# Two-layer gated linear attention, Hyena convolution and gated FFN forward pass

A Trainium2 kernel in raw Bass, and a series of changes to it. Each change is traced through the code, then its result is given.

Each of the two layers walks 25 input-projection slots, then output, FFN and down-projection units, with weights split into a rounded part and a remainder so that three matmul passes are summed in PSUM. During the slots the engines also run attention steps for four heads and a Hyena long convolution: token transposes, a forward transform, a product with the filter spectrum, an inverse transform and a gating. The scalar engine rounds weights and copies PSUM, the vector engine does elementwise work, Pool forms remainders and exponents, and the sync queue loads weight units. Each engine runs its own in-order program. Named `Signal` counters, which grow by a fixed amount per layer, order the engines; several scratch buffers such as `u_tok`, `prod` and `sq` share bytes from `xs_at` on.

## The inputs

The reference program's inputs, by name, type and shape:

~~~text
x_prompt: float32 [1, 256, 1024]
x_sample: float32 [1, 256, 1024]
norm_mix: float32 [2, 1024]
w_in: float32 [2, 1024, 3104]
gla_wg_f: float32 [2, 16, 256]
gla_bg_f: float32 [2, 256]
gla_wg_b: float32 [2, 16, 256]
gla_bg_b: float32 [2, 256]
gla_norm: float32 [2, 128]
hy_conv_w: float32 [2, 3, 1536]
hy_conv_b: float32 [2, 1536]
hy_w1: float32 [2, 17, 64]
hy_b1: float32 [2, 64]
hy_freq1: float32 [2, 64]
hy_w2: float32 [2, 64, 64]
hy_b2: float32 [2, 64]
hy_freq2: float32 [2, 64]
hy_w3: float32 [2, 64, 2048]
hy_skip: float32 [2, 2, 512]
hy_norm: float32 [2, 512]
w_out: float32 [2, 1024, 1024]
norm_ffn: float32 [2, 1024]
w_gate: float32 [2, 1024, 2816]
w_up: float32 [2, 1024, 2816]
w_down: float32 [2, 2816, 1024]
norm_final: float32 [1024]
~~~

## The kernel

This version passes the check below. Parts that the changes do not touch are left out, as marked.

~~~python
import math
from contextlib import ExitStack
import numpy as np
import concourse.bass as bass
from concourse import mybir
F32 = mybir.dt.float32
F32R = mybir.dt.float32r
U8 = mybir.dt.uint8
ALU = mybir.AluOpType
ACT = mybir.ActivationFunctionType
P = 128
D_MODEL, SEQ, NSEQ, DEPTH = 1024, 256, 2, 2
TOK = SEQ * NSEQ
HEADS, DK, DV, RANK, TEMP = 4, 64, 128, 16, 16.0
HY, ORDERS = 512, 2
EMB, FFN_HY = 17, 64
D_FF = 2816
EPS = 1e-6
KT = D_MODEL // P
FT = D_FF // P
CT = HY // P
TT = TOK // P
HALF = D_MODEL // 2
U_GLR = 0
U_OUT = 25
U_FFN = U_OUT + KT
U_DOWN = U_FFN + 2 * FT
UNITS = U_DOWN + FT
RING, RAW = 3, 2
KINDS = (("glr", 0), ("q", 0), ("q", 1), ("k", 0), ("k", 1), ("v", 0), ("hv", 0), ("hv", 1), ("hv", 2), ("hv", 3),
         ("v", 1), ("x1", 0), ("x1", 1), ("x1", 2), ("x1", 3), ("v", 2), ("v", 3),
         ("x2", 0), ("x2", 1), ("x2", 2), ("x2", 3), ("r", 0), ("r", 1), ("r", 2), ("r", 3))
BRANCH = {"hv": 0, "x1": CT, "x2": 2 * CT}
EVACS = [sum(k in ("v", "r") for k, _ in KINDS[:t + 1]) for t in range(U_OUT)]
CONVS = [sum(k in BRANCH for k, _ in KINDS[:t + 1]) for t in range(U_OUT)]
GROUP = 3
OUT_BANKS = ((2, 3), (4, 5), (0, 1), (6, 7))
DOWN_BANKS = ((6, 7), (0, 1), (2, 3), (4, 5))
START_BANKS = ((0, 1), (2, 3), (6, 7), (4, 5))
FREE_BANKS = (0, 1, 6, 7)
LEVELS = (128, 64, 32, 16, 8, 4, 2, 1)
MASKED = (16, 8, 4, 2, 1)
BLOCK = 64
NEAR = 2 * MASKED[0]
STEPS = ((0,), (1, 2), (3, 4, 5), (6, 7))
STEP_OF = (0, 1, 1, 2, 2, 2, 3, 3)
PUTS = (0, 0, 0, 6)
FACT = 6
LA, FB = 2, 4
V_AT = {(7, 0): 0, (11, 1): 1, (16, 0): 2, (17, 0): 3}
T_AT = {(10, 0): 0, (12, 0): 1, (16, 1): 2, (19, 1): 3}
D_AT = {(10, 1): 0, (11, 0): 1, (15, 0): 2, (15, 1): 3, (18, 1): 4, (19, 0): 5, (21, 0): 6, (21, 1): 7}
B_AT = {(13, 0): 0, (14, 1): 1, (17, 1): 2, (18, 0): 3, (20, 0): 4, (20, 1): 5, (22, 1): 6, (23, 0): 7}
W3_AT = {(5, 0): (0, 0), (5, 1): (0, 1), (7, 1): (1, 0), (8, 0): (1, 1)}
S_AT = ({(6, 0): (0, 2), (6, 1): (2, 4), (8, 1): (4, 6), (9, 0): (6, 8)},
        {(0, 1): (0, 2), (1, 1): (2, 4), (2, 1): (4, 6), (3, 1): (6, 8)})
C_CW = 0
C_CB = C_CW + 3 * 12
C_GN = C_CB + 12
C_BG = C_GN + 1
C_HN = C_BG + HEADS
# ... lines 62 to 65 left out
C_Z = C_F2 + 1
C_MISC = C_Z + HEADS * P
# ... lines 68 to 70 left out
N_PAR = C_W3 + ORDERS * HY
SKIP_ROW = 64
K_ID = 0
K_FEAT = K_ID + P + P // 2
K_DFT = K_FEAT + SEQ
K_INV = K_DFT + 4 * 2 * P
K_WIN = K_INV + 4 * P
N_CST = K_WIN + 2 * HY
COMPS = 4
F_NET1, F_NET2, F_W3A, F_W3B = 5, 8, 11, 14
def aside(g):
    n = g % UNITS
    if n in (U_FFN, U_FFN + 1):
        return n - U_FFN
    return n if n < 2 and g >= UNITS else None
RINGED = [g for g in range(DEPTH * UNITS) if aside(g) is None]
PLACE = {g: i for i, g in enumerate(RINGED)}
class Signal:
    def __init__(self, sem, per_layer):
        self.sem, self.per_layer = sem, per_layer
    def at(self, L, n):
        return L * self.per_layer + n
class Steps:
    def __init__(self, sem):
        self.sem, self.n = sem, 0
    def next(self):
        self.n += 1
        return self.n
def build(nc, x_d, units_d, par_d, cst_d, mask_d, gain_d, y_d):
    with ExitStack() as ctx:
        base = (nc.sbuf_base + 63) // 64 * 64
        place = [base]
        def sb(name, cols, dt=F32, at=None):
            size = cols * (1 if dt == U8 else 4)
            off = at
            if at is None:
                off = place[0]
                place[0] += (size + 31) // 32 * 32
            return nc.alloc_sbuf_tensor_at(name, [P, cols], dt, offset=off)
        def sem(name):
            return ctx.enter_context(nc.semaphore(name))
# ... lines 112 to 127 left out
        oss = sb("oss", HEADS * TT)
        u_tok = sb("u_tok", 2 * HY, at=xs_at)[:, :].rearrange("p (t c) -> p t c", t=2)
        prod = sb("prod", 2 * HY, at=xs_at + 8 * HY)[:, :].rearrange("p (r c) -> p r c", r=2)
        sq = sb("sq", 2 * D_MODEL, at=xs_at)[:, :].rearrange("p (s c t) -> p s c t", s=NSEQ, c=CT)
        sg = sb("sg", 2 * TOK, at=xs_at)[:, :].rearrange("p (r t) -> p r t", r=2)
        hid = sb("hid", 2 * TOK, at=xs_at + 8 * TOK)[:, :].rearrange("p (r t) -> p r t", r=2)
        place[0] += (base - place[0]) % 256
        mix = place[0]
        g12 = sb("g12", 2 * HEADS * TOK)
        g1 = g12[:, 0:HEADS * TOK].rearrange("p (h t) -> p h t", h=HEADS)
        g2 = g12[:, HEADS * TOK:2 * HEADS * TOK].rearrange("p (h t) -> p h t", h=HEADS)
        w_aside = sb("w_aside", 4 * 1024, F32R, at=mix)[:, :].rearrange("p (r v c) -> p r v c", r=2, v=2)
        cum_at = place[0]
# ... lines 141 to 177 left out
        u_seq = u.rearrange("p c (s t) -> p c s t", s=NSEQ)
        ident = cst[:, K_ID:K_ID + P]
        feat = cst[0:EMB, K_FEAT:K_FEAT + SEQ]
        skip_sel = cst[:, K_ID + SKIP_ROW:K_ID + SKIP_ROW + P]
        dft = cst[:, K_DFT:K_INV].rearrange("p (f k c) -> p f k c", f=COMPS, k=2)
        inv = cst[:, K_INV:K_WIN].rearrange("p (f t) -> p f t", f=4)
        even_odd = ((prod[:, 0], prod[:, 1]), (spec[:, 0], spec[:, 1]))
        win = cst[:, K_WIN:N_CST].rearrange("p (t c) -> p t c", t=2)
        ps = ctx.enter_context(nc.psum_tensor("ps", [P, 8, TOK], F32))
        def w_tile(g, part):
            r = aside(g)
            return (w_hi, w_lo)[part][:, PLACE[g] % RING] if r is None else w_aside[:, r, part]
        def net_bank(L, n):
            return 6 + n if L == 0 else n
        def w3_bank(L, n):
            return 6 + n % 2 if L == 0 else FREE_BANKS[n]
        def norm_banks(b):
            return START_BANKS if b == 0 else OUT_BANKS if b % 2 else DOWN_BANKS
# ... lines 196 to 214 left out
        hy_inv = Signal(sem("s_hy_inv"), 1)
        hy_rms = Signal(sem("s_hy_rms"), 1)
        osq = Signal(sem("s_osq"), 4)
        osum = Signal(sem("s_osum"), 4)
        o_ms = Signal(sem("s_o_ms"), 1)
        o_rms = Signal(sem("s_o_rms"), 1)
        o_inv = Signal(sem("s_o_inv"), 1)
        osc = Signal(sem("s_osc"), 4)
        otp = Signal(sem("s_otp"), 4)
        normed = Signal(sem("s_normed"), 8)
        ahi = Signal(sem("s_ahi"), 8)
        alo = Signal(sem("s_alo"), 8)
        glrt = Signal(sem("s_glrt"), 1)
# ... lines 228 to 256 left out
        oc = Signal(sem("s_oc"), 4)
        utp = Signal(sem("s_utp"), 8)
        utc = Signal(sem("s_utc"), 8)
        ufp = Signal(sem("s_ufp"), 8)
        prd = Signal(sem("s_prd"), 8)
        yfd = Signal(sem("s_yfd"), 8)
        folded = Signal(sem("s_folded"), 4)
        invp = Signal(sem("s_invp"), 8)
        gated = Signal(sem("s_gated"), 8)
        gate = Signal(sem("s_gate"), FT)
        hidn = Signal(sem("s_hidn"), FT)
        hhi = Signal(sem("s_hhi"), FT)
        hlo = Signal(sem("s_hlo"), FT)
        dve = Steps(sem("s_dve"))
        acs = Steps(sem("s_acs"))
        def lvl(h, l):
            return h * len(LEVELS) + l
        def level_cols(l):
            at = TT * NEAR * (l - STEPS[STEP_OF[l]][0])
            return slice(at, at + TT * NEAR)
        def pairs(h, s):
            first = g1[:, h]
            return bass.AP(first.tensor, first.offset,
                           [list(first.ap[0]), [2 * s, TOK // (2 * s)], [HEADS * TOK + s, 2], [1, s]])
        def step_at(n):
            return divmod(n, len(STEPS)) if 0 <= n < HEADS * len(STEPS) else None
        def split(t, s):
            return t.rearrange("p (n e s) -> p n e s", e=2, s=s)
        def half(n):
            return slice(HALF * n, HALF * n + HALF)
        def tok(tt):
            return slice(P * tt, P * tt + P)
# ... lines 289 to 291 left out
            def load_unit(g):
                if g >= RAW:
                    sp.wait_ge(s_lo, g - RAW + 1)
                sp.dma_start(w_raw[:, g % RAW], units_d[g]).then_inc(s_raw[g % RAW], 16)
# ... lines 296 to 325 left out
        def _(act):
            def hi_unit(g):
# ... lines 328 to 335 left out
                else:
                    act.wait_ge(pair.sem, pair.at(g // UNITS, 16))
                nc.scalar.activation(w_tile(g, 0), w_raw[:, g % RAW], ACT.Copy).then_inc(s_hi, 1)
            def x_square(b, tt):
                for n in range(2):
# ... lines 341 to 348 left out
            def x_root(b, tt):
                act.wait_ge(xpre.sem, xpre.at(b, tt + 1))
                act.wait_ge(xsq.sem, xsq.at(b, 2 * tt + 2))
                nc.scalar.activation(rs[:, tt:tt + 1], ss[:, 2 * tt + 1:2 * tt + 2], ACT.Sqrt,
                                     bias=rs[:, TT + tt:TT + tt + 1], scale=1.0 / D_MODEL).then_inc(xrt.sem, 1)
            def x_round(b, tt):
                for n in range(2):
# ... lines 356 to 359 left out
            def norm(b, nxt):
                if b:
                    hi_unit(nxt)
                x_square(b, 0)
                x_root(b, 0)
                if b:
                    hi_unit(nxt + 1)
                x_square(b, 1)
                x_root(b, 1)
                x_round(b, 0)
                if not b:
                    hi_unit(nxt)
                x_square(b, 2)
                x_root(b, 2)
                x_round(b, 1)
                x_square(b, 3)
                x_root(b, 3)
                x_round(b, 2)
                x_round(b, 3)
                if not b:
                    hi_unit(nxt + 1)
            def round_tile(L, n):
                act.wait_ge(normed.sem, normed.at(L, n + 1))
                dst, src = (mg_hi[:, n], silu_r[:, n]) if n < HEADS else (mh_hi[:, n - HEADS], u[:, 8 + n - HEADS])
                nc.scalar.activation(dst, src, ACT.Copy).then_inc(ahi.sem, 1)
            def sine_of(L, n, dst, rows):
                act.wait_ge(turned.sem, turned.at(L, n + 1))
                nc.scalar.activation(dst[0:rows, :], arg[0:rows, :], ACT.Sin).then_inc(sine.sem, 1)
            def filter_copy(L, a, b):
                for n in range(a, b):
                    act.wait_ge(kfp.sem, kfp.at(L, n + 1))
                    nc.scalar.activation(kf[:, n // COMPS, n % COMPS], ps[:, 6 + n % 2, :], ACT.Copy)\
                        .then_inc(kfc.sem, 1)
# ... lines 393 to 404 left out
            def shift_sums(L, h):
                act.wait_ge(scan.sem, scan.at(L, h + 1))
                b, c = (t[:, h].rearrange("p (s t) -> p s t", s=NSEQ) for t in (bt, cum))
                nc.scalar.activation(b[0:DK], c[0:DK], ACT.Copy)
                nc.scalar.activation(b[DK:P, :, 1:SEQ], c[DK:P, :, 0:SEQ - 1], ACT.Copy).then_inc(btd.sem, 1)
            def evacuate(L, t):
                kind, i = KINDS[t]
# ... lines 412 to 415 left out
                if kind == "glr":
                    nc.scalar.activation(glr_t[:, :], b, ACT.Copy).then_inc(glrt.sem, 1)
                elif kind == "v":
                    nc.scalar.activation(u[:, 8 + i], b, ACT.Copy).then_inc(evac.sem, 1)
                elif kind == "r":
                    if i == 0:
                        act.wait_ge(prd.sem, prd.at(L, 4))
                    nc.scalar.activation(silu_r[:, i], b, ACT.Silu).then_inc(evac.sem, 1)
                else:
# ... lines 425 to 429 left out
                    nc.scalar.activation(u[:, c], b, ACT.Identity, bias=par[:, C_CB + c:C_CB + c + 1],
                                         scale=par[:, C_CW + 12 + c:C_CW + 13 + c]).then_inc(mid.sem, 1)
            def factors(L, slot, late):
                hp = step_at(slot - 4)
                if hp:
                    for l in STEPS[hp[1]][2:] if late else STEPS[hp[1]][:2]:
# ... lines 436 to 441 left out
                        nc.scalar.activation(ps[:, FB + n % 2, :], ring[:, n % FACT], ACT.Exp,
                                             scale=1.0 / TEMP).then_inc(fact.sem, 1)
            def cross_level(L, h):
                act.wait_ge(pair.sem, pair.at(L, 4 * h + 1))
# ... lines 446 to 448 left out
                nc.scalar.activation(amat[:, 1, :, 1], ps[:, LA + 1, 0:SEQ].rearrange("p (s i) -> p s i", s=NSEQ),
                                     ACT.Copy).then_inc(cross.sem, 1)
            def big_levels(L, h):
                act.wait_ge(pair.sem, pair.at(L, 4 * h + 2))
# ... lines 453 to 471 left out
            def v_copy(L, h):
# ... lines 473 to 475 left out
                nc.scalar.activation(v_tok[:, h].rearrange("p t c -> p (t c)"), ps[:, 6 + h % 2, :],
                                     ACT.Copy).then_inc(vtc.sem, 1)
            def o_copy(L, h):
                act.wait_ge(op_.sem, op_.at(L, h + 1))
                if h + 1 < HEADS:
                    act.wait_ge(pair.sem, pair.at(L, 4 * h + 5))
                o = ps[:, LA:LA + 2, SEQ:2 * SEQ]
                nc.scalar.activation(v_tok[:, h].rearrange("p (b t) c -> p b (t c)", b=2), o, ACT.Copy).then_inc(oc.sem, 1)
                nc.scalar.activation(o, o, ACT.Square).then_inc(osq.sem, 1)
            def turn_copy(L, i):
                for t in range(2):
                    act.wait_ge(utp.sem, utp.at(L, 2 * i + t + 1))
                    nc.scalar.activation(u_tok[:, t], ps[:, 6 + t, :], ACT.Copy).then_inc(utc.sem, 1)
            def hyena_square(L, s):
                if s == 0:
                    act.wait_ge(gated.sem, gated.at(L, 6))
                    act.wait_ge(ufp.sem, ufp.at(L, 8))
                else:
                    act.wait_ge(gated.sem, gated.at(L, 8))
                nc.scalar.activation(sq[:, s], u[:, 8:12, SEQ * s:SEQ * s + SEQ], ACT.Square).then_inc(sqd.sem, 1)
            norm(0, 0)
            for L in range(DEPTH):
                for slot in range(U_OUT):
                    if L == 0 and (slot - 1, 1) in S_AT[L]:
                        filter_copy(L, *S_AT[L][slot - 1, 1])
                    factors(L, slot, False)
# ... lines 502 to 515 left out
                        if slot == 4 * h + 9:
                            o_copy(L, h)
                    if slot == 21:
                        act.wait_ge(o_ms.sem, o_ms.at(L, 1))
                        nc.scalar.activation(oss[:, :], oss[:, :], ACT.Sqrt).then_inc(o_rms.sem, 1)
                    if slot == 22:
                        act.wait_ge(o_inv.sem, o_inv.at(L, 1))
                        for h in range(HEADS):
                            for n in range(TT):
                                k = TT * h + n
                                last = nc.scalar.activation(v_tok[:, h, n], v_tok[:, h, n], ACT.Copy, scale=oss[:, k:k + 1])
                            last.then_inc(osc.sem, 1)
                        hyena_square(L, 0)
                    if slot == 24:
                        hyena_square(L, 1)
                        round_tile(L, 0)
                        round_tile(L, 1)
                    if (slot, 0) in V_AT:
# ... lines 534 to 567 left out
                for f in range(FT):
# ... lines 569 to 575 left out
                    act.wait_ge(hidn.sem, hidn.at(L, f + 1))
                    nc.scalar.activation(hid_hi[:, f], hid[:, f % 2], ACT.Copy).then_inc(hhi.sem, 1)
                    if L + 1 < DEPTH:
                        if f == F_NET1 + 1:
# ... lines 580 to 592 left out
        def _(pool):
            def lo_unit(g):
                if g >= DEPTH * UNITS:
                    return
                pool.wait_ge(s_hi, g + 1)
                nc.gpsimd.tensor_tensor(w_tile(g, 1), w_raw[:, g % RAW], w_tile(g, 0).bitcast(F32),
                                        ALU.subtract).then_inc(s_lo, 1)
            def rest_tile(L, n):
                pool.wait_ge(ahi.sem, ahi.at(L, n + 1))
                if n < HEADS:
                    lo, src, hi = mg_lo[:, n], silu_r[:, n], mg_hi[:, n]
                else:
                    lo, src, hi = mh_lo[:, n - HEADS], u[:, 8 + n - HEADS], mh_hi[:, n - HEADS]
                nc.gpsimd.tensor_tensor(lo, src, hi.bitcast(F32), ALU.subtract).then_inc(alo.sem, 1)
            def exponents(L, slot):
                hp = step_at(slot - 3)
                if not hp:
                    return
                h, p = hp
                if p == 0:
                    pool.wait_ge(btd.sem, btd.at(L, h + 1))
                for l in STEPS[p]:
                    s, n = LEVELS[l], lvl(h, l)
                    if n >= FACT:
                        old_h, old_l = divmod(n - FACT, len(LEVELS))
                        pool.wait_ge(pair.sem, pair.at(L, 4 * old_h + STEP_OF[old_l] + 1))
                    elif l == 4:
                        pool.wait_ge(zp.sem, zp.at(L, HEADS))
                    d, b = split(ring[:, n % FACT], s), split(bt[:, h], s)
                    m = cum[:, h, s - 1:TOK:2 * s].unsqueeze(2).to_broadcast([P, TOK // (2 * s), s])
                    nc.gpsimd.tensor_tensor(d[:, :, 0], m, b[:, :, 0], ALU.subtract)
                    nc.gpsimd.tensor_tensor(d[:, :, 1], b[:, :, 1], m, ALU.subtract).then_inc(expo.sem, 1)
            nc.gpsimd.memset(ones[:, :], 1.0).then_inc(s_ones, 1)
            lo_unit(0)
            lo_unit(1)
            for L in range(DEPTH):
                for slot in range(U_OUT):
                    exponents(L, slot)
                    lo_unit(L * UNITS + slot + 2)
                for h in range(HEADS):
                    rest_tile(L, h)
                lo_unit(L * UNITS + U_OUT + 2)
                lo_unit(L * UNITS + U_OUT + 3)
                rest_tile(L, 4)
                rest_tile(L, 5)
                lo_unit(L * UNITS + U_OUT + 4)
# ... lines 639 to 642 left out
                for f in range(FT):
                    g = L * UNITS + U_FFN + 2 * f
                    lo_unit(g + 2)
                    lo_unit(g + 3)
                    pool.wait_ge(hhi.sem, hhi.at(L, f + 1))
                    nc.gpsimd.tensor_tensor(hid_lo[:, f], hid[:, f % 2], hid_hi[:, f].bitcast(F32),
                                            ALU.subtract).then_inc(hlo.sem, 1)
                for f in range(2, FT + 2):
                    lo_unit(L * UNITS + U_DOWN + f)
        @block.vector
        def _(v):
            def x_add(b, tt):
                for n in range(2):
                    if n == 0:
                        v.wait_ge(outp.sem, outp.at(b - 1, tt + 1))
                    nc.vector.tensor_tensor(x[:, tt, half(n)], x[:, tt, half(n)], ps[:, norm_banks(b)[tt][n], :],
                                            ALU.add).then_inc(xres.sem, 1)
            def x_mean(b, tt):
                v.wait_ge(xsq.sem, xsq.at(b, 2 * tt + 1))
                nc.vector.tensor_scalar(rs[:, TT + tt:TT + tt + 1], ss[:, 2 * tt:2 * tt + 1], 1.0 / D_MODEL, EPS,
                                        ALU.mult, ALU.add).then_inc(xpre.sem, 1)
            def x_gain(b, tt):
                if tt == 0:
# ... lines 666 to 675 left out
            def x_diagonal(b, tt):
                v.wait_ge(xrt.sem, xrt.at(b, tt + 1))
                a = dve.next()
                nc.vector.reciprocal(rs[:, tt:tt + 1], rs[:, tt:tt + 1]).then_inc(dve.sem, 1)
                v.wait_ge(dve.sem, a)
                nc.vector.tensor_scalar(diag[:, tt % 2], ident, rs[:, tt:tt + 1], None, ALU.mult).then_inc(xdg.sem, 1)
            def x_scale(b, tt):
                v.wait_ge(xrt.sem, xrt.at(b, tt + 1))
                a = dve.next()
                nc.vector.reciprocal(rs[:, tt:tt + 1], rs[:, tt:tt + 1]).then_inc(dve.sem, 1)
                if tt == 0:
                    v.wait_ge(s_gain, 16 * (b + 1))
                v.wait_ge(dve.sem, a)
                for n in range(2):
                    nc.vector.scalar_tensor_tensor(out=x[:, tt, half(n)], in0=x[:, tt, half(n)],
                                                   scalar=rs[:, tt:tt + 1], in1=gain[:, half(n)], op0=ALU.mult,
                                                   op1=ALU.mult).then_inc(xsd.sem, 1)
            def x_rest(b, tt, n):
                v.wait_ge(xhi.sem, xhi.at(b, 2 * tt + n + 1))
                nc.vector.tensor_tensor(h_lo[:, 4 * n:4 * n + 4, tok(tt)],
                                        ps[:, norm_banks(b)[tt][n], :].rearrange("p (k t) -> p k t", k=4),
                                        h_hi[:, 4 * n:4 * n + 4, tok(tt)].bitcast(F32),
                                        ALU.subtract).then_inc(xlo.sem, 1)
            def norm(b):
                for tt in range(TT):
                    if b:
                        x_add(b, tt)
                    x_gain(b, tt)
                    x_mean(b, tt)
                    if tt == 1:
                        x_rest(b, 0, 0)
                    x_diagonal(b, tt)
                    if tt == 1:
                        x_rest(b, 0, 1)
                    if tt == 2:
                        x_rest(b, 1, 0)
                        x_rest(b, 1, 1)
                for tt in range(2, TT):
                    x_rest(b, tt, 0)
                    x_rest(b, tt, 1)
            def norm_final(b):
                for tt in range(TT):
                    x_add(b, tt)
                    x_mean(b, tt)
                    x_scale(b, tt)
            def reduce_turn(L, n, rows, bank, b, f):
                t = arg[0:rows, :]
                k = turn[0:rows, :]
                v.wait_ge(net.sem, net.at(L, n + 1))
                if n:
                    v.wait_ge(sine.sem, sine.at(L, n))
                a = dve.next()
                nc.vector.tensor_scalar(t, ps[0:rows, bank, 0:SEQ], par[0:rows, b:b + 1], par[0:rows, f:f + 1],
                                        ALU.add, ALU.mult).then_inc(dve.sem, 1)
                v.wait_ge(dve.sem, a)
                magic = 1.5 * 2.0 ** 23
                a = dve.next()
                nc.vector.tensor_scalar(k, t, 1.0 / (2 * math.pi), magic, ALU.mult, ALU.add).then_inc(dve.sem, 1)
                v.wait_ge(dve.sem, a)
                a = dve.next()
                nc.vector.tensor_scalar(k, k, -magic, None, ALU.add).then_inc(dve.sem, 1)
                v.wait_ge(dve.sem, a)
                for c in TURN_PARTS:
                    a = dve.next()
                    nc.vector.scalar_tensor_tensor(out=t, in0=k, scalar=-c, in1=t, op0=ALU.mult,
                                                   op1=ALU.add).then_inc(dve.sem, 1)
                    v.wait_ge(dve.sem, a)
                nc.vector.tensor_scalar(t, t, PI_BELOW, -PI_BELOW, ALU.min, ALU.max).then_inc(turned.sem, 1)
            def hidden_pair(L):
# ... lines 745 to 747 left out
                nc.vector.tensor_scalar(hid_b[FFN_HY:P, :], hid_a[FFN_HY:P, :], -1.0, None, ALU.mult)\
                    .then_inc(dve.sem, 1)
                v.wait_ge(dve.sem, a)
                nc.vector.memset(hid_a[FFN_HY:P, 0:1], 0.0).then_inc(hidab.sem, 1)
            def window(L, o, t):
                for k in range(2):
                    n = 2 * t + k
                    v.wait_ge(abp.sem, abp.at(L, 4 * o + n + 1))
                    nc.vector.tensor_tensor(ab[o][:, t, k], ps[:, w3_bank(L, n), :], win[:, t], ALU.mult)\
                        .then_inc(abw.sem, 1)
            def gate_parts(L):
                for h in range(HEADS):
                    v.wait_ge(zabs.sem, zabs.at(L, h + 1))
                    nc.vector.tensor_scalar(zneg[:, h], ps[:, 2 + h, :], par[:, C_BG + h:C_BG + h + 1], 0.0,
                                            ALU.add, ALU.min).then_inc(zmin.sem, 1)
                nc.vector.memset(bt.rearrange("p h (s t) -> p (h s) t", s=NSEQ)[DK:P, :, 0:1], 0.0)
            def evacuate(L, t):
# ... lines 765 to 782 left out
            def scaled(L, slot):
                hp = step_at(slot - 4)
                if not hp:
                    return
                h, p = hp
                if p == 0:
                    v.wait_ge(qk.sem, qk.at(L, 3 + h // 2))
                for l in STEPS[p]:
                    s, n = LEVELS[l], lvl(h, l)
                    v.wait_ge(fact.sem, fact.at(L, n + 1))
                    nc.vector.tensor_tensor(split(ring[:, n % FACT], s), pairs(h, s), split(ps[:, FB + n % 2, :], s),
                                            ALU.mult).then_inc(xld.sem, 1)
            def put_levels(L, slot):
                hp = step_at(slot - 5)
                if not hp or hp[1] < 2:
                    return
                h, p = hp
                v.wait_ge(pair.sem, pair.at(L, 4 * h + p + 1))
                if p == 2:
                    v.wait_ge(big.sem, big.at(L, h + 1))
                done = 10 * h + PUTS[p]
                for l in STEPS[p]:
                    for way in range(2):
                        if done:
                            v.wait_ge(put.sem, put.at(L, done))
                        nc.vector.copy_predicated(
                            near, mask[:, l - 3, way].unsqueeze(1).to_broadcast([P, TT, NEAR]),
                            ps[:, LA + way, level_cols(l)].rearrange("p (n c) -> p n c", n=TT))\
                            .then_inc(put.sem, 1)
                        done += 1
            def short_conv(L, t):
                kind, i = KINDS[t]
                if kind not in BRANCH:
                    return
                c = BRANCH[kind] + i
                b = ps[:, t % 2, :].rearrange("p (s t) -> p s t", s=NSEQ)
                v.wait_ge(mid.sem, mid.at(L, CONVS[t]))
                a = dve.next()
                nc.vector.scalar_tensor_tensor(out=u_seq[:, c, :, 1:SEQ], in0=b[:, :, 0:SEQ - 1],
                                               scalar=par[:, C_CW + c:C_CW + c + 1], in1=u_seq[:, c, :, 1:SEQ],
                                               op0=ALU.mult, op1=ALU.add).then_inc(dve.sem, 1)
                v.wait_ge(dve.sem, a)
                nc.vector.scalar_tensor_tensor(out=u_seq[:, c, :, 0:SEQ - 1], in0=b[:, :, 1:SEQ],
                                               scalar=par[:, C_CW + 24 + c:C_CW + 25 + c],
                                               in1=u_seq[:, c, :, 0:SEQ - 1],
                                               op0=ALU.mult, op1=ALU.add).then_inc(conv.sem, 1)
            def products(L, n):
                o, d = n // 4, n % 2
                ur, ui = ps[:, 6, :], ps[:, 7, :]
                kr, ki = kf[:, o, 2 * d], kf[:, o, 2 * d + 1]
                re, im = spec[:, 2 * d], spec[:, 2 * d + 1]
                v.wait_ge(ufp.sem, ufp.at(L, n + 1))
                if n:
                    v.wait_ge(yfd.sem, yfd.at(L, n))
                nc.vector.tensor_tensor(re, ur, kr, ALU.mult)
                nc.vector.tensor_tensor(prod[:, 0], ui, ki, ALU.mult)
                nc.vector.tensor_tensor(prod[:, 1], ur, ki, ALU.mult)
                nc.vector.tensor_tensor(im, ui, kr, ALU.mult).then_inc(prd.sem, 1)
                v.wait_ge(prd.sem, prd.at(L, n + 1))
                nc.vector.tensor_tensor(re, re, prod[:, 0], ALU.subtract)
                nc.vector.tensor_tensor(im, im, prod[:, 1], ALU.add).then_inc(yfd.sem, 1)
                if d:
                    v.wait_ge(yfd.sem, yfd.at(L, n + 1))
                    for c in range(2):
                        nc.vector.tensor_tensor(even_odd[0][c], spec[:, c], spec[:, 2 + c], ALU.add)
                    for c in range(2):
                        last = nc.vector.tensor_tensor(even_odd[1][c], spec[:, c], spec[:, 2 + c], ALU.subtract)
                    last.then_inc(folded.sem, 1)
            def gating(L, n):
                o, s, b = n // 4, n // 2 % 2, n % 2
                v.wait_ge(conv.sem, conv.at(L, CONVS[KINDS.index((("x1", "x2")[o], 2 * b + 1))]))
                v.wait_ge(invp.sem, invp.at(L, n + 1))
                z = u[:, 4 * (o + 1) + 2 * b:4 * (o + 1) + 2 * b + 2, SEQ * s:SEQ * s + SEQ]
                z = z.rearrange("p c (t e) -> p c t e", e=2)
                nc.vector.tensor_tensor(z, ps[:, 6 + b, :].rearrange("p (c e t) -> p c t e", c=2, e=2), z, ALU.mult)\
                    .then_inc(gated.sem, 1)
            def o_sum(L, h):
                v.wait_ge(osq.sem, osq.at(L, h + 1))
                nc.vector.tensor_reduce(oss[:, TT * h:TT * h + TT].rearrange("p (b t) -> p b t", b=2),
                                        ps[:, LA:LA + 2, SEQ:2 * SEQ].rearrange("p b (t c) -> p b t c", t=2),
                                        mybir.AxisListType.X, ALU.add).then_inc(osum.sem, 1)
            def o_gate(L, h):
                v.wait_ge(otp.sem, otp.at(L, h + 1))
                v.wait_ge(evac.sem, evac.at(L, EVACS[U_OUT - HEADS + h]))
                nc.vector.scalar_tensor_tensor(out=silu_r[:, h], in0=ps[:, 2 + h, :], scalar=par[:, C_GN:C_GN + 1],
                                               in1=silu_r[:, h], op0=ALU.mult, op1=ALU.mult).then_inc(normed.sem, 1)
            norm(0)
            v.wait_ge(s_mask, 16)
# ... lines 871 to 873 left out
            for L in range(DEPTH):
                for slot in range(U_OUT):
                    if L == 0 and slot == 0:
                        reduce_turn(L, 0, FFN_HY, net_bank(L, 0), C_B1, C_F1)
                    if L == 0 and slot == 2:
                        reduce_turn(L, 1, P, net_bank(L, 1), C_B2, C_F2)
                    if L == 0 and (slot - 1, 1) in W3_AT:
                        window(L, *W3_AT[slot - 1, 1])
                    if (slot - 1, 1) in D_AT:
                        products(L, D_AT[slot - 1, 1])
                    if slot:
                        short_conv(L, slot - 1)
                    if (slot - 1, 1) in B_AT:
                        gating(L, B_AT[slot - 1, 1])
                    put_levels(L, slot)
                    scaled(L, slot)
                    if slot == 1:
                        gate_parts(L)
                    if slot == 2:
                        gate_sums(L, 0)
                    if KINDS[slot][0] in ("q", "k"):
                        evacuate(L, slot)
                    if slot in (2, 4, 5):
# ... lines 897 to 900 left out
                        if slot == 5:
                            v.wait_ge(s_dft, 16)
                        window(L, *W3_AT[slot, 0])
                    for h in range(HEADS):
                        if slot == 4 * h + 9:
                            o_sum(L, h)
                    if slot == 21:
                        v.wait_ge(osum.sem, osum.at(L, HEADS))
                        nc.vector.tensor_scalar(oss[:, :], oss[:, :], 1.0 / DV, EPS, ALU.mult, ALU.add)\
                            .then_inc(o_ms.sem, 1)
                    if slot == 22:
                        v.wait_ge(o_rms.sem, o_rms.at(L, 1))
                        nc.vector.reciprocal(oss[:, :], oss[:, :]).then_inc(o_inv.sem, 1)
                    if slot == 24:
                        o_gate(L, 0)
                        o_gate(L, 1)
                        o_gate(L, 2)
                    if (slot, 0) in D_AT:
                        products(L, D_AT[slot, 0])
                    if (slot, 0) in B_AT:
                        gating(L, B_AT[slot, 0])
                o_gate(L, 3)
                v.wait_ge(stat.sem, stat.at(L, 2))
                nc.vector.tensor_scalar(rstd, ps[:, 6, :], 1.0 / HY, EPS, ALU.mult, ALU.add).then_inc(hy_ms.sem, 1)
                v.wait_ge(hy_ms.sem, hy_ms.at(L, 1))
                nc.vector.reciprocal(rstd, rstd).then_inc(hy_inv.sem, 1)
                v.wait_ge(hy_rms.sem, hy_rms.at(L, 1))
                for c in range(CT):
                    nc.vector.scalar_tensor_tensor(out=u[:, 8 + c], in0=u[:, 8 + c],
                                                   scalar=par[:, C_HN + c:C_HN + c + 1], in1=rstd,
                                                   op0=ALU.mult, op1=ALU.mult).then_inc(normed.sem, 1)
                norm(2 * L + 1)
                for f in range(FT):
# ... lines 934 to 958 left out
        def _(pe):
            def passes(out, g, k, act_hi, act_lo, start, stop):
                hi, lo = (w_tile(g, part)[:, P * k:P * k + P] for part in range(2))
                nc.tensor.matmul(out, hi, act_hi, start=start, stop=False)
                nc.tensor.matmul(out, hi, act_lo, start=False, stop=False)
                return nc.tensor.matmul(out, lo, act_hi, start=False, stop=stop)
# ... lines 965 to 992 left out
            def net_one(L):
                pe.wait_ge(s_par, 16 * (L + 1))
                nc.tensor.matmul(ps[0:FFN_HY, net_bank(L, 0), 0:SEQ], par[0:EMB, C_W1:C_W1 + FFN_HY], feat, start=True,
                                 stop=True).then_inc(net.sem, 1)
            def net_two(L):
                pe.wait_ge(sine.sem, sine.at(L, 1))
                nc.tensor.matmul(ps[:, net_bank(L, 1), 0:SEQ], par[0:FFN_HY, C_W2:C_W2 + P], hid1[0:FFN_HY, :],
                                 start=True, stop=True).then_inc(net.sem, 1)
# ... lines 1001 to 1086 left out
            def turn_v(L, h):
# ... lines 1088 to 1091 left out
                if h in (1, 2):
                    pe.wait_ge(prd.sem, prd.at(L, 2 * h))
                if h == 3:
                    pe.wait_ge(utc.sem, utc.at(L, 6))
# ... lines 1096 to 1109 left out
            def turn_o(L, h):
                pe.wait_ge(osc.sem, osc.at(L, h + 1))
                for n in range(TT):
                    last = nc.tensor.transpose(ps[:, 2 + h, P * n:P * n + P], v_tok[:, h, n], ident)
                last.then_inc(otp.sem, 1)
            def turn_tokens(L, i):
                o, s = divmod(i, 2)
                if i < 2:
                    pe.wait_ge(conv.sem, conv.at(L, CT))
                    pe.wait_ge(vtc.sem, vtc.at(L, i + 1))
                    pe.wait_ge(kfc.sem, kfc.at(L, 8))
                else:
                    pe.wait_ge(gated.sem, gated.at(L, 2 * s + 2))
                    pe.wait_ge(vtc.sem, vtc.at(L, HEADS if s else 3))
                if i:
                    pe.wait_ge(prd.sem, prd.at(L, 2 * i))
                for t in range(2):
                    for c in range(CT):
                        last = nc.tensor.transpose(ps[:, 6 + t, P * c:P * c + P],
                                                   u[:, 4 * o + c, SEQ * s + P * t:SEQ * s + P * t + P], ident)
                    last.then_inc(utp.sem, 1)
            def spectrum(L, n):
                i, d = divmod(n, 2)
                if d:
                    pe.wait_ge(prd.sem, prd.at(L, n))
                else:
                    pe.wait_ge(utc.sem, utc.at(L, 2 * i + 2))
                    if i:
                        pe.wait_ge(gated.sem, gated.at(L, 2 * i))
                for f in range(2):
                    for t in range(2):
                        last = nc.tensor.matmul(ps[:, 6 + f, :], dft[:, 2 * d + f, t], u_tok[:, t],
                                                start=t == 0, stop=t == 1)
                last.then_inc(ufp.sem, 1)
            def back(L, n):
                i, b = divmod(n, 2)
                pe.wait_ge(folded.sem, folded.at(L, i + 1))
                if i < 3:
                    pe.wait_ge(utc.sem, utc.at(L, 2 * i + 4))
                if i == 1:
                    pe.wait_ge(vtc.sem, vtc.at(L, HEADS))
                for c in range(2):
                    for e in range(2):
                        for f in range(2):
                            last = nc.tensor.matmul(ps[:, 6 + b, SEQ * c + P * e:SEQ * c + P * e + P],
                                                    even_odd[e][f][:, P * (2 * b + c):P * (2 * b + c) + P],
                                                    inv[:, 2 * e + f], start=f == 0, stop=f == 1)
                last.then_inc(invp.sem, 1)
            def sum_square(L, s):
                pe.wait_ge(sqd.sem, sqd.at(L, s + 1))
                pe.wait_ge(gated.sem, gated.at(L, 7))
                for c in range(CT):
                    last = nc.tensor.matmul(ps[:, 6, SEQ * s:SEQ * s + SEQ], ones[:, :], sq[:, s, c],
                                            start=c == 0, stop=c == CT - 1)
                last.then_inc(stat.sem, 1)
            def side(L, slot, at):
# ... lines 1166 to 1183 left out
                if (slot, at) in V_AT:
                    turn_v(L, V_AT[slot, at])
                if (slot, at) in T_AT:
                    turn_tokens(L, T_AT[slot, at])
                if (slot, at) in D_AT:
                    spectrum(L, D_AT[slot, at])
                if (slot, at) in B_AT:
                    back(L, B_AT[slot, at])
                if (slot, at) == (23, 0):
                    turn_o(L, 2)
                    turn_o(L, 3)
                if (slot, at) == (23, 1):
                    if L == 0:
                        pe.wait_ge(s_ones, 1)
# ... lines 1198 to 1318 left out
TURN_PARTS = (6.28125, 0.0019350051879882812, 3.019916050561733e-07)
PI_BELOW = 3.1415925
def constants():
    t = np.arange(SEQ)
    n = 2 * SEQ
    def angle(f):
        return np.pi * ((t[:, None] * (2 * f[None, :] + 1)) % (2 * n)) / n
    f = np.arange(P)
    g = SEQ - 1 - f
    dft = np.stack([np.cos(angle(f)), -np.sin(angle(f)), np.cos(angle(g)), np.sin(angle(g))])
    back = np.stack([dft[c, e::2].T for e in range(2) for c in range(2)]) * 2.0 / n
    dft = dft.reshape(COMPS, 2, P, P).transpose(2, 0, 1, 3).reshape(P, -1)
    back = back.transpose(1, 0, 2).reshape(P, -1)
    pos = np.linspace(0.0, 1.0, SEQ, dtype=np.float32)
    w = (np.float32(2.0 * math.pi / SEQ) * np.arange(SEQ, dtype=np.float32))[:, None]
    bands = np.linspace(1e-4, 7.0, 8, dtype=np.float32)
    feats = np.concatenate([pos[:, None], np.cos(bands * w), -np.sin(bands * w)], axis=-1)
# ... lines 1336 to 1348 left out
def columns(v):
    return v.reshape(-1, P).T
def pack_units(a, L):
    def tiles(w):
        return w.reshape(KT, P, -1, P).transpose(2, 1, 0, 3).reshape(-1, P, KT * P)
    w_in = a["w_in"][L]
    first = {"q": 0, "k": 256, "v": 512, "r": 1024, "hv": 1568, "x1": 2080, "x2": 2592}
    cols = [np.tile(w_in[:, 1536:1568], (1, 4)) if kind == "glr" else w_in[:, first[kind] + P * i:first[kind] + P * i + P]
# ... lines 1357 to 1386 left out
def kernel(**inputs):
# ... lines 1388 to 1402 left out
    args = [nc.dram_tensor(n, v.shape, mybir.dt.from_np(v.dtype), kind="ExternalInput").ap()
            for n, v in arrays.items()]
    y = nc.dram_tensor("out_y", (TT, P, D_MODEL), F32, kind="ExternalOutput").ap()
# ... lines 1406 to 1410 left out
~~~

## The check

Each version is built for the chip and then run in the instruction-level simulator with its race detector on. The run must end, and the outputs must be finite and agree with the reference within bounds. A version can fail by a data race (a PSUM bank conflict among them), a semaphore race, a deadlock, NaN or inf, wrong values, a read of memory that it has not written, or a refusal by the build. The simulator fills memory that was never written with NaN and refuses most reads of bytes that still belong to an earlier tile.

## Change 1, to the kernel above

~~~diff
--- before.py
+++ after.py
@@ -50,7 +50,8 @@
 V_AT = {(7, 0): 0, (11, 1): 1, (16, 0): 2, (17, 0): 3}
 T_AT = {(10, 0): 0, (12, 0): 1, (16, 1): 2, (19, 1): 3}
 D_AT = {(10, 1): 0, (11, 0): 1, (15, 0): 2, (15, 1): 3, (18, 1): 4, (19, 0): 5, (21, 0): 6, (21, 1): 7}
-B_AT = {(13, 0): 0, (14, 1): 1, (17, 1): 2, (18, 0): 3, (20, 0): 4, (20, 1): 5, (22, 1): 6, (23, 0): 7}
+B_AT = {(13, 0): (0,), (14, 1): (1,), (17, 1): (2,), (18, 0): (3,), (20, 1): (4, 5), (23, 0): (6, 7)}
+SUMS_AT = {11: 0, 12: 1, 15: 2, 16: 3, 19: 4, 20: 5, 21: 6, 22: 7}
 W3_AT = {(5, 0): (0, 0), (5, 1): (0, 1), (7, 1): (1, 0), (8, 0): (1, 1)}
 S_AT = ({(6, 0): (0, 2), (6, 1): (2, 4), (8, 1): (4, 6), (9, 0): (6, 8)},
         {(0, 1): (0, 2), (1, 1): (2, 4), (2, 1): (4, 6), (3, 1): (6, 8)})
@@ -838,6 +839,9 @@
                 nc.vector.tensor_tensor(prod[:, 0], ui, ki, ALU.mult)
                 nc.vector.tensor_tensor(prod[:, 1], ur, ki, ALU.mult)
                 nc.vector.tensor_tensor(im, ui, kr, ALU.mult).then_inc(prd.sem, 1)
+            def spectrum_sums(L, n):
+                d = n % 2
+                re, im = spec[:, 2 * d], spec[:, 2 * d + 1]
                 v.wait_ge(prd.sem, prd.at(L, n + 1))
                 nc.vector.tensor_tensor(re, re, prod[:, 0], ALU.subtract)
                 nc.vector.tensor_tensor(im, im, prod[:, 1], ALU.add).then_inc(yfd.sem, 1)
@@ -879,14 +883,23 @@
                         reduce_turn(L, 1, P, net_bank(L, 1), C_B2, C_F2)
                     if L == 0 and (slot - 1, 1) in W3_AT:
                         window(L, *W3_AT[slot - 1, 1])
+                    if slot == 21:
+                        v.wait_ge(osum.sem, osum.at(L, HEADS))
+                        nc.vector.tensor_scalar(oss[:, :], oss[:, :], 1.0 / DV, EPS, ALU.mult, ALU.add)\
+                            .then_inc(o_ms.sem, 1)
+                    if slot == 22:
+                        v.wait_ge(o_rms.sem, o_rms.at(L, 1))
+                        nc.vector.reciprocal(oss[:, :], oss[:, :]).then_inc(o_inv.sem, 1)
                     if (slot - 1, 1) in D_AT:
                         products(L, D_AT[slot - 1, 1])
                     if slot:
                         short_conv(L, slot - 1)
-                    if (slot - 1, 1) in B_AT:
-                        gating(L, B_AT[slot - 1, 1])
+                    for n in B_AT.get((slot - 1, 1), ()):
+                        gating(L, n)
                     put_levels(L, slot)
                     scaled(L, slot)
+                    if slot in SUMS_AT and (slot, 0) not in D_AT:
+                        spectrum_sums(L, SUMS_AT[slot])
                     if slot == 1:
                         gate_parts(L)
                     if slot == 2:
@@ -904,21 +917,18 @@
                     for h in range(HEADS):
                         if slot == 4 * h + 9:
                             o_sum(L, h)
-                    if slot == 21:
-                        v.wait_ge(osum.sem, osum.at(L, HEADS))
-                        nc.vector.tensor_scalar(oss[:, :], oss[:, :], 1.0 / DV, EPS, ALU.mult, ALU.add)\
-                            .then_inc(o_ms.sem, 1)
-                    if slot == 22:
-                        v.wait_ge(o_rms.sem, o_rms.at(L, 1))
-                        nc.vector.reciprocal(oss[:, :], oss[:, :]).then_inc(o_inv.sem, 1)
                     if slot == 24:
                         o_gate(L, 0)
                         o_gate(L, 1)
                         o_gate(L, 2)
-                    if (slot, 0) in D_AT:
+                    if slot in SUMS_AT and (slot, 0) in D_AT:
+                        if slot in (11, 19):
+                            spectrum_sums(L, SUMS_AT[slot])
                         products(L, D_AT[slot, 0])
-                    if (slot, 0) in B_AT:
-                        gating(L, B_AT[slot, 0])
+                        if slot in (15, 21):
+                            spectrum_sums(L, SUMS_AT[slot])
+                    for n in B_AT.get((slot, 0), ()):
+                        gating(L, n)
                 o_gate(L, 3)
                 v.wait_ge(stat.sem, stat.at(L, 2))
                 nc.vector.tensor_scalar(rstd, ps[:, 6, :], 1.0 / HY, EPS, ALU.mult, ALU.add).then_inc(hy_ms.sem, 1)
@@ -1187,8 +1197,8 @@
                     turn_tokens(L, T_AT[slot, at])
                 if (slot, at) in D_AT:
                     spectrum(L, D_AT[slot, at])
-                if (slot, at) in B_AT:
-                    back(L, B_AT[slot, at])
+                for n in B_AT.get((slot, at), ()):
+                    back(L, n)
                 if (slot, at) == (23, 0):
                     turn_o(L, 2)
                     turn_o(L, 3)
~~~

The vector engine's re/im combination is split from `products` into `spectrum_sums`, scheduled by `SUMS_AT`, the `B_AT` entries are grouped, and the `oss` scaling and reciprocal move nearer the start of slots 21 and 22. Two things are to be checked: whether each `spectrum_sums` runs between its own `products` and the next, and whether all increments that the moved `osum` wait needs can arrive before it.

`D_AT` and `SUMS_AT` fix this vector order. Slot 11 runs `products` 0, sums 0, `products` 1, and slot 12 runs sums 1. Slots 15 and 16 run `products` 2 and 3, each followed by its sums in the same slot. Slots 19 and 20 repeat the first pattern with 4 and 5, and slots 21 and 22 the second with 6 and 7. Each `spectrum_sums(n)` therefore stands between `products(n)` and the next one's wait on `yfd`, and that place holds.

`osum` is raised only by `o_sum`, on the vector engine itself, where `slot == 4 * h + 9`: slots 9, 13, 17 and 21. The moved `v.wait_ge(osum.sem, osum.at(L, HEADS))` asks for 4 in layer 0 and stands at the start of slot 21, ahead of the loop that calls `o_sum(0, 3)`.

On arrival `s_osum` holds 3. The fourth increment lies behind the wait in the same in-order program, so it never comes. `o_ms` is then never raised, the scalar engine stops at `act.wait_ge(o_ms.sem, o_ms.at(L, 1))`, and Pool's `lo_unit` starves on `s_hi`: a deadlock.

Verdict: it deadlocks.

Result: the version deadlocked.

~~~text
DeadlockException: Deadlock detected!
simulate(): machine quiescent with 56 timeline(s) still parked — deadlock:
  core 0 I-160: parked on SemWait { wait: SyncWait { sync_type: semaphore, id: 115, ant_name: Some("s_lo"), wait_mode: sem_ge_imm, wait_value: Some(25), wait_reg: None }, receive_overhead_ns: 0 }
  core 0 I-2386: parked on SemWait { wait: SyncWait { sync_type: semaphore, id: 114, ant_name: Some("s_hi"), wait_mode: sem_ge_imm, wait_value: Some(25), wait_reg: None }, receive_overhead_ns: 35 }
  core 0 I-2388: parked on DeviceAcquire { device: Engine { engine: Pool, component: WAIT_STAGE }, role: OTHER, parts: DeviceParts { mask: 65535, mode: 0 } }
  core 0 I-2390: parked on DeviceAcquire { device: Engine { engine: Pool, component: WAIT_STAGE }, role: OTHER, parts: DeviceParts { mask: 65535, mode: 0 } }
[cut]
~~~

## Change 2, to the kernel above

~~~diff
--- before.py
+++ after.py
@@ -74,7 +74,7 @@
 K_FEAT = K_ID + P + P // 2
 K_DFT = K_FEAT + SEQ
 K_INV = K_DFT + 4 * 2 * P
-K_WIN = K_INV + 4 * P
+K_WIN = K_INV + 4 * SEQ
 N_CST = K_WIN + 2 * HY
 COMPS = 4
 F_NET1, F_NET2, F_W3A, F_W3B = 5, 8, 11, 14
@@ -181,7 +181,6 @@
         skip_sel = cst[:, K_ID + SKIP_ROW:K_ID + SKIP_ROW + P]
         dft = cst[:, K_DFT:K_INV].rearrange("p (f k c) -> p f k c", f=COMPS, k=2)
         inv = cst[:, K_INV:K_WIN].rearrange("p (f t) -> p f t", f=4)
-        even_odd = ((prod[:, 0], prod[:, 1]), (spec[:, 0], spec[:, 1]))
         win = cst[:, K_WIN:N_CST].rearrange("p (t c) -> p t c", t=2)
         ps = ctx.enter_context(nc.psum_tensor("ps", [P, 8, TOK], F32))
         def w_tile(g, part):
@@ -260,7 +259,6 @@
         ufp = Signal(sem("s_ufp"), 8)
         prd = Signal(sem("s_prd"), 8)
         yfd = Signal(sem("s_yfd"), 8)
-        folded = Signal(sem("s_folded"), 4)
         invp = Signal(sem("s_invp"), 8)
         gated = Signal(sem("s_gated"), 8)
         gate = Signal(sem("s_gate"), FT)
@@ -492,6 +490,7 @@
                     act.wait_ge(ufp.sem, ufp.at(L, 8))
                 else:
                     act.wait_ge(gated.sem, gated.at(L, 8))
+                    act.wait_ge(yfd.sem, yfd.at(L, 8))
                 nc.scalar.activation(sq[:, s], u[:, 8:12, SEQ * s:SEQ * s + SEQ], ACT.Square).then_inc(sqd.sem, 1)
             norm(0, 0)
             for L in range(DEPTH):
@@ -622,13 +621,23 @@
                     m = cum[:, h, s - 1:TOK:2 * s].unsqueeze(2).to_broadcast([P, TOK // (2 * s), s])
                     nc.gpsimd.tensor_tensor(d[:, :, 0], m, b[:, :, 0], ALU.subtract)
                     nc.gpsimd.tensor_tensor(d[:, :, 1], b[:, :, 1], m, ALU.subtract).then_inc(expo.sem, 1)
+            def sums(L, n):
+                pool.wait_ge(prd.sem, prd.at(L, n + 1))
+                d = n % 2
+                re, im = spec[:, 2 * d], spec[:, 2 * d + 1]
+                nc.gpsimd.tensor_tensor(re, re, prod[:, 0], ALU.subtract)
+                nc.gpsimd.tensor_tensor(im, im, prod[:, 1], ALU.add).then_inc(yfd.sem, 1)
             nc.gpsimd.memset(ones[:, :], 1.0).then_inc(s_ones, 1)
             lo_unit(0)
             lo_unit(1)
             for L in range(DEPTH):
                 for slot in range(U_OUT):
+                    if (slot - 1, 1) in D_AT:
+                        sums(L, D_AT[slot - 1, 1])
                     exponents(L, slot)
                     lo_unit(L * UNITS + slot + 2)
+                    if (slot, 0) in D_AT:
+                        sums(L, D_AT[slot, 0])
                 for h in range(HEADS):
                     rest_tile(L, h)
                 lo_unit(L * UNITS + U_OUT + 2)
@@ -830,31 +839,19 @@
                 o, d = n // 4, n % 2
                 ur, ui = ps[:, 6, :], ps[:, 7, :]
                 kr, ki = kf[:, o, 2 * d], kf[:, o, 2 * d + 1]
-                re, im = spec[:, 2 * d], spec[:, 2 * d + 1]
                 v.wait_ge(ufp.sem, ufp.at(L, n + 1))
                 if n:
                     v.wait_ge(yfd.sem, yfd.at(L, n))
-                nc.vector.tensor_tensor(re, ur, kr, ALU.mult)
+                nc.vector.tensor_tensor(spec[:, 2 * d], ur, kr, ALU.mult)
                 nc.vector.tensor_tensor(prod[:, 0], ui, ki, ALU.mult)
                 nc.vector.tensor_tensor(prod[:, 1], ur, ki, ALU.mult)
-                nc.vector.tensor_tensor(im, ui, kr, ALU.mult).then_inc(prd.sem, 1)
-                v.wait_ge(prd.sem, prd.at(L, n + 1))
-                nc.vector.tensor_tensor(re, re, prod[:, 0], ALU.subtract)
-                nc.vector.tensor_tensor(im, im, prod[:, 1], ALU.add).then_inc(yfd.sem, 1)
-                if d:
-                    v.wait_ge(yfd.sem, yfd.at(L, n + 1))
-                    for c in range(2):
-                        nc.vector.tensor_tensor(even_odd[0][c], spec[:, c], spec[:, 2 + c], ALU.add)
-                    for c in range(2):
-                        last = nc.vector.tensor_tensor(even_odd[1][c], spec[:, c], spec[:, 2 + c], ALU.subtract)
-                    last.then_inc(folded.sem, 1)
+                nc.vector.tensor_tensor(spec[:, 2 * d + 1], ui, kr, ALU.mult).then_inc(prd.sem, 1)
             def gating(L, n):
                 o, s, b = n // 4, n // 2 % 2, n % 2
                 v.wait_ge(conv.sem, conv.at(L, CONVS[KINDS.index((("x1", "x2")[o], 2 * b + 1))]))
                 v.wait_ge(invp.sem, invp.at(L, n + 1))
                 z = u[:, 4 * (o + 1) + 2 * b:4 * (o + 1) + 2 * b + 2, SEQ * s:SEQ * s + SEQ]
-                z = z.rearrange("p c (t e) -> p c t e", e=2)
-                nc.vector.tensor_tensor(z, ps[:, 6 + b, :].rearrange("p (c e t) -> p c t e", c=2, e=2), z, ALU.mult)\
+                nc.vector.tensor_tensor(z, ps[:, 6 + b, :].rearrange("p (c t) -> p c t", c=2), z, ALU.mult)\
                     .then_inc(gated.sem, 1)
             def o_sum(L, h):
                 v.wait_ge(osq.sem, osq.at(L, h + 1))
@@ -1143,17 +1140,16 @@
                 last.then_inc(ufp.sem, 1)
             def back(L, n):
                 i, b = divmod(n, 2)
-                pe.wait_ge(folded.sem, folded.at(L, i + 1))
+                pe.wait_ge(yfd.sem, yfd.at(L, 2 * i + 2))
                 if i < 3:
                     pe.wait_ge(utc.sem, utc.at(L, 2 * i + 4))
                 if i == 1:
                     pe.wait_ge(vtc.sem, vtc.at(L, HEADS))
                 for c in range(2):
-                    for e in range(2):
-                        for f in range(2):
-                            last = nc.tensor.matmul(ps[:, 6 + b, SEQ * c + P * e:SEQ * c + P * e + P],
-                                                    even_odd[e][f][:, P * (2 * b + c):P * (2 * b + c) + P],
-                                                    inv[:, 2 * e + f], start=f == 0, stop=f == 1)
+                    for f in range(COMPS):
+                        last = nc.tensor.matmul(ps[:, 6 + b, SEQ * c:SEQ * c + SEQ],
+                                                spec[:, f, P * (2 * b + c):P * (2 * b + c) + P], inv[:, f],
+                                                start=f == 0, stop=f == COMPS - 1)
                 last.then_inc(invp.sem, 1)
             def sum_square(L, s):
                 pe.wait_ge(sqd.sem, sqd.at(L, s + 1))
@@ -1324,9 +1320,8 @@
     def angle(f):
         return np.pi * ((t[:, None] * (2 * f[None, :] + 1)) % (2 * n)) / n
     f = np.arange(P)
-    g = SEQ - 1 - f
-    dft = np.stack([np.cos(angle(f)), -np.sin(angle(f)), np.cos(angle(g)), np.sin(angle(g))])
-    back = np.stack([dft[c, e::2].T for e in range(2) for c in range(2)]) * 2.0 / n
+    dft = np.stack([np.cos(angle(f)), -np.sin(angle(f)), np.cos(angle(f + P)), -np.sin(angle(f + P))])
+    back = dft.transpose(0, 2, 1) * 2.0 / n
     dft = dft.reshape(COMPS, 2, P, P).transpose(2, 0, 1, 3).reshape(P, -1)
     back = back.transpose(1, 0, 2).reshape(P, -1)
     pos = np.linspace(0.0, 1.0, SEQ, dtype=np.float32)
~~~

The even/odd folding is replaced by a four-component inverse over all `SEQ` positions, and the re/im combination moves from the vector engine to `sums` on Pool. Two things are to be checked: whether `prd` and `yfd` order every access to `spec` and `prod` among `products`, `sums` and `back`, and whether the tables from `constants` match the `inv` layout and the new `back` and `gating`.

`products(n)` writes two parts of `spec` and both of `prod`, and its fourth instruction raises `prd`; the vector queue is strict FIFO, as the Trainium skill's PSUM page states. `sums(n)` waits for `prd` n + 1 and raises `yfd` with its second instruction. The next `products` waits for that `yfd` before rewriting `prod`. `back` waits on `yfd.at(L, 2 * i + 2)`, both sums of its pair. `products(2i)` rewrites `spec` only after `ufp` 2i + 1, and `spectrum(2i)` waits for `gated` 2i, which follows both `back` calls of the previous pair. Pool calls `sums` eight times a layer, in the slots where the vector engine calls `products`. By then Pool has run `exponents` for the step that `factors` takes in that slot and `lo_unit` for units past that slot, so a wait in `sums` does not hold back the engines that it depends on.

`dft` now holds cos and -sin of bins f and f + 128. `back` in `constants` becomes [128, 4, 256], or 1024 columns, and `K_INV + 4 * SEQ` reserves 1024, so `inv[:, f]` is 256 wide. Four accumulating matmuls form Re·cos - Im·sin in each 256-column half of bank `6 + b`, one group ending before the next starts. Time is in natural order, which is what the `(c t)` view in `gating` multiplies.

Verdict: it passes the check.

Result: the version passed the check.

## Change 3, on top of change 2

~~~diff
--- before.py
+++ after.py
@@ -131,7 +131,6 @@
         sq = sb("sq", 2 * D_MODEL, at=xs_at)[:, :].rearrange("p (s c t) -> p s c t", s=NSEQ, c=CT)
         sg = sb("sg", 2 * TOK, at=xs_at)[:, :].rearrange("p (r t) -> p r t", r=2)
         hid = sb("hid", 2 * TOK, at=xs_at + 8 * TOK)[:, :].rearrange("p (r t) -> p r t", r=2)
-        place[0] += (base - place[0]) % 256
         mix = place[0]
         g12 = sb("g12", 2 * HEADS * TOK)
         g1 = g12[:, 0:HEADS * TOK].rearrange("p (h t) -> p h t", h=HEADS)
@@ -259,6 +258,7 @@
         ufp = Signal(sem("s_ufp"), 8)
         prd = Signal(sem("s_prd"), 8)
         yfd = Signal(sem("s_yfd"), 8)
+        folded = Signal(sem("s_folded"), 4)
         invp = Signal(sem("s_invp"), 8)
         gated = Signal(sem("s_gated"), 8)
         gate = Signal(sem("s_gate"), FT)
@@ -518,12 +518,6 @@
                         act.wait_ge(o_ms.sem, o_ms.at(L, 1))
                         nc.scalar.activation(oss[:, :], oss[:, :], ACT.Sqrt).then_inc(o_rms.sem, 1)
                     if slot == 22:
-                        act.wait_ge(o_inv.sem, o_inv.at(L, 1))
-                        for h in range(HEADS):
-                            for n in range(TT):
-                                k = TT * h + n
-                                last = nc.scalar.activation(v_tok[:, h, n], v_tok[:, h, n], ACT.Copy, scale=oss[:, k:k + 1])
-                            last.then_inc(osc.sem, 1)
                         hyena_square(L, 0)
                     if slot == 24:
                         hyena_square(L, 1)
@@ -907,7 +901,14 @@
                             .then_inc(o_ms.sem, 1)
                     if slot == 22:
                         v.wait_ge(o_rms.sem, o_rms.at(L, 1))
-                        nc.vector.reciprocal(oss[:, :], oss[:, :]).then_inc(o_inv.sem, 1)
+                        a = dve.next()
+                        nc.vector.reciprocal(oss[:, :], oss[:, :]).then_inc(dve.sem, 1)
+                        v.wait_ge(dve.sem, a)
+                        for h in range(HEADS):
+                            nc.vector.tensor_tensor(
+                                v_tok[:, h], v_tok[:, h],
+                                oss[:, TT * h:TT * h + TT].unsqueeze(2).to_broadcast([P, TT, DV]),
+                                ALU.mult).then_inc(osc.sem, 1)
                     if slot == 24:
                         o_gate(L, 0)
                         o_gate(L, 1)
~~~

The scaling of `v_tok` by `oss` moves from the scalar engine to the vector engine, the 256-byte rounding before `mix` is dropped, and a `folded` signal is declared. Two things are to be checked: whether `o_copy`'s writes to `v_tok` and the reciprocal of `oss` are complete before the multiplies that signal `osc`, and whether the buffers placed from `mix` onward remain correctly placed without the rounding.

`o_copy(L, h)` writes `v_tok[:, h]` with a Copy and then raises `osq` with a Square behind it on the same scalar queue. The vector engine waits for `osq` h + 1 in each `o_sum`, the last in slot 21, so all four copies are complete before slot 22. There it waits for `o_rms` 1, which the scalar Sqrt of `oss` raises, takes the reciprocal with an increment of `dve.sem`, and waits `v.wait_ge(dve.sem, a)` before the first multiply. Each multiply covers [128, 4, 128] with `oss` columns `TT * h` to `TT * h + 3`, the indices of the removed loop, and raises `osc` once: four per layer, as `turn_o` counts. The scalar wait on `o_inv` leaves with its increment. `hyena_square(L, 0)` keeps its own waits on `gated` 6 and `ufp` 8. `folded` has no user.

`base` is a multiple of 64 and `sb` advances in multiples of 32, so `mix` is still 32-byte aligned, enough for 4-byte elements, and starts where the last placed buffer ends. `g12` and `w_aside` both start at `mix` and both take 16384 bytes per partition, so their overlay is unchanged.

Verdict: it passes the check.

Result: the version passed the check.

## Change 4, on top of change 2

~~~diff
--- before.py
+++ after.py
@@ -131,7 +131,6 @@
         sq = sb("sq", 2 * D_MODEL, at=xs_at)[:, :].rearrange("p (s c t) -> p s c t", s=NSEQ, c=CT)
         sg = sb("sg", 2 * TOK, at=xs_at)[:, :].rearrange("p (r t) -> p r t", r=2)
         hid = sb("hid", 2 * TOK, at=xs_at + 8 * TOK)[:, :].rearrange("p (r t) -> p r t", r=2)
-        place[0] += (base - place[0]) % 256
         mix = place[0]
         g12 = sb("g12", 2 * HEADS * TOK)
         g1 = g12[:, 0:HEADS * TOK].rearrange("p (h t) -> p h t", h=HEADS)
@@ -490,7 +489,6 @@
                     act.wait_ge(ufp.sem, ufp.at(L, 8))
                 else:
                     act.wait_ge(gated.sem, gated.at(L, 8))
-                    act.wait_ge(yfd.sem, yfd.at(L, 8))
                 nc.scalar.activation(sq[:, s], u[:, 8:12, SEQ * s:SEQ * s + SEQ], ACT.Square).then_inc(sqd.sem, 1)
             norm(0, 0)
             for L in range(DEPTH):
~~~

The 256-byte rounding before `mix` is dropped, and `hyena_square` no longer waits on `yfd` before its second square. Two things are to be checked: whether the wait on `gated` alone guarantees that Pool's `sums` has finished reading `prod` before `sq[:, 1]` overwrites those bytes, and whether the buffers placed from `mix` onward remain correctly placed without the rounding.

`prod` starts at `xs_at + 8 * HY`, 4096 bytes past `xs_at`, and is 4096 bytes long. `sq[:, 1]` starts 4 · 256 elements, also 4096 bytes, past `xs_at` and has the same length, so the second square overwrites exactly `prod`. The remaining wait is `gated.at(L, 8)`. The eighth `gated` comes from `gating(L, 7)`, which waits for `invp` 8. That comes from `back(L, 7)`, which has i = 3 and waits on `yfd.at(L, 2 * i + 2)`, that is `yfd` 8. The eighth `yfd` rides on the second instruction of `sums(L, 7)`, behind every Pool read of `prod` in the layer. The chain `yfd` 8, `invp` 8, `gated` 8 therefore carries the order that the dropped wait stated directly.

`sb` advances `place[0]` by sizes rounded up to 32 bytes and `base` is a multiple of 64, so `mix` without the rounding is a multiple of 32 at the end of the placed buffers. That suits 4-byte elements. `w_aside` is placed with `at=mix` and `g12` begins there too, 16384 bytes each, so they overlay exactly as intended and `cum_at` follows both.

Verdict: it passes the check.

Result: the version passed the check.
